# A change to a kernel

A Trainium2 kernel in raw Bass. Each change is traced through the code before it is run; then its result is given, and at the end why.

## The inputs

From the reference program:

~~~python
D_MODEL = 1024
BATCH = 1
SEQ = 512
DEPTH = 2
GRID_W = 64
CTX_LEN = 256
N_EVEN = (DEPTH + 1) // 2
N_ODD = DEPTH // 2
EPS = 1e-6
ROPE_BASE = 10000.0
RET_HEADS = 4
RET_DK = 128
RET_DV = 128
RET_CHUNK = 128
RET_QK = RET_HEADS * RET_DK
RET_VW = RET_HEADS * RET_DV
LRU_WIDTH = 512
LRU_BLOCKS = 8
LRU_BLOCK = LRU_WIDTH // LRU_BLOCKS
LRU_CONV = 4
LRU_C = 8.0
AB_SPLITS = (RET_QK, 2 * RET_QK, 2 * RET_QK + RET_VW, 2 * RET_QK + 2 * RET_VW,
             2 * RET_QK + 2 * RET_VW + LRU_WIDTH)
AB_IN = 2 * RET_QK + 2 * RET_VW + 2 * LRU_WIDTH
AB_MIX = RET_VW + LRU_WIDTH
MLA_HEADS = 16
MLA_NOPE = 64
MLA_ROPE = 32
MLA_V = 64
MLA_Q_RANK = 384
MLA_KV_RANK = 256
MLA_IN = MLA_Q_RANK + MLA_KV_RANK + MLA_ROPE
MLA_Q_BLOCK = 128
MLA_SCALE = (MLA_NOPE + MLA_ROPE) ** -0.5
MOE_GROUPS = 4
MOE_PER_GROUP = 8
MOE_EXPERTS = MOE_GROUPS * MOE_PER_GROUP
MOE_TOPK = 2
MOE_HIDDEN = 512
MOE_BLOCK = 128
kernel_name = 'hybrid_retention_rglru_mla_hmoe_dit'
~~~

The reference program's inputs, by name, type and shape:

~~~text
x: float32 [1, 512, 1024]
c: float32 [1, 1024]
ctx: float32 [1, 256, 1024]
c_ctx: float32 [1024]
ada_w: float32 [2, 1024, 6144]
ada_b: float32 [2, 6144]
norm_g: float32 [2, 2, 1024]
ab_w_in: float32 [1, 1024, 3072]
ab_w_out: float32 [1, 1024, 1024]
ret_decay_logit: float32 [1, 2, 4]
lru_conv_w: float32 [1, 4, 512]
lru_conv_b: float32 [1, 512]
lru_gate_w: float32 [1, 2, 2, 8, 64, 64]
lru_gate_b: float32 [1, 2, 2, 512]
lru_lambda: float32 [1, 2, 512]
mla_w_in: float32 [1, 1024, 672]
mla_q_norm_g: float32 [1, 384]
mla_kv_norm_g: float32 [1, 256]
mla_w_uq: float32 [1, 384, 1536]
mla_w_ukv: float32 [1, 256, 2048]
mla_w_out: float32 [1, 1024, 1024]
moe_group_w: float32 [2, 1024, 4]
moe_group_b: float32 [2, 4]
moe_expert_w: float32 [2, 1024, 32]
moe_expert_b: float32 [2, 32]
moe_w_gate: float32 [2, 32, 1024, 512]
moe_w_up: float32 [2, 32, 1024, 512]
moe_w_down: float32 [2, 32, 512, 1024]
final_norm_g: float32 [1024]
~~~

## The kernel

This version passes the check below. Parts that the changes do not touch are left out, as marked.

~~~python
import math
from contextlib import ExitStack
import numpy as np
import concourse.bass as bass
from concourse import mybir
F32 = mybir.dt.float32
I32 = mybir.dt.int32
ALU = mybir.AluOpType
ACT = mybir.ActivationFunctionType
AX = mybir.AxisListType.X
P = 128
DM = 1024
SEQ = 512
CTX = 256
TOK = CTX + SEQ
DEPTH = 2
KD = DM // P
CT = CTX // P
NT = TOK // P
# ... lines 20 to 22 left out
RH, RD = 4, 128
LW = 512
LT = LW // P
# ... lines 26 to 29 left out
AH, NOPE, ROPE, VD = 16, 64, 32, 64
# ... lines 31 to 33 left out
E = G * EPG
HID = 512
# ... lines 36 to 42 stand in the diff
    def __call__(self, ins):
        self.n += 1
        ins.then_inc(self.sem, 1)
        self.eng.wait_ge(self.sem, self.n)
class Scope:
    def __init__(self, nc, tag):
        self.nc, self.tag, self.stack, self.sems = nc, tag, ExitStack(), []
# ... lines 50 to 57 left out
    def sb(self, name, shape, dt=F32):
        return self.stack.enter_context(self.nc.sbuf_tensor(f"{self.tag}_{name}", shape, dt))
    def ps(self, name, shape, dt=F32):
        return self.stack.enter_context(self.nc.psum_tensor(f"{self.tag}_{name}", shape, dt))
    def sem(self, name):
        self.sems.append(self.nc.alloc_semaphore(f"{self.tag}_{name}"))
        return self.sems[-1]
# ... lines 65 to 67 left out
    V = nc.vector
# ... lines 69 to 88 left out
def carve(space):
    used = [0]
    def piece(_name, shape):
        size = math.prod(shape[1:])
        part = space[:, used[0]:used[0] + size]
        used[0] += size
        if len(shape) == 3:
            return part.rearrange("p (a b) -> p a b", a=shape[1])
        if len(shape) == 4:
            return part.rearrange("p (a b c) -> p a b c", a=shape[1], b=shape[2])
        return part
    return piece
class RowNorm:
    def __init__(self, nc, c, a, s, t0, x_ready, sb):
        self.nc, self.c, self.a, self.t0, self.x_ready, self.T = nc, c, a, t0, x_ready, NT - t0
        T = self.T
        self.g = sb("ng", [P, DM])
        self.junk = sb("njunk", [P, DM])
        self.ms, self.root, self.rstd, self.tmp = (s.sb(n, [P, T]) for n in ("nms", "nroot", "nrstd", "ntmp"))
        self.eps = s.sb("neps", [P, 1])
        self.g_ready, self.eps_set, self.sq_done, self.root_done = (
            s.sem(n) for n in ("norm_g_ready", "norm_eps_set", "norm_sq_done", "norm_root_done"))
# ... lines 111 to 125 left out
    def __init__(self, nc, c, a, s, layer, sub, t0, x_ready, h_out=None, sb=None, hT_free=None,
                 pairs=1, logits=None):
        sb = sb or s.sb
        super().__init__(nc, c, a, s, t0, x_ready, sb)
        self.layer, self.sub, self.h_out, self.hT_free = layer, sub, h_out, hT_free
        self.HB = 2
        self.streams = range(1 if t0 else 2)
        self.mb = sb("nmb", [P, len(self.streams), 2, DM])
        self.h = sb("nh", [P, self.HB, DM])
        self.pairs = pairs
        self.tp = [s.ps(f"ntp{i}", [P, 4, P]) for i in range(2 * pairs)]
        if logits is not None:
            self.lps = logits
            self.rw = sb("nrw", [P, KD, ROUTES])
            self.rb = sb("nrb", [P, ROUTES])
            self.rw_ready, self.lg_done, self.lg_out = (s.sem(n) for n in ("rw_ready", "lg_done", "lg_out"))
        self.m_ready, self.m_done, self.scaled, self.h_done, self.tr_done, self.ev_act, self.ev_dve = (
            s.sem(n) for n in ("norm_m_ready", "norm_m_done", "norm_scaled", "norm_h_done", "norm_tr_done", "norm_ev_act", "norm_ev_dve"))
        self.h_stored = [s.sem(f"norm_h_stored{i}") for i in range(self.HB)]
# ... lines 145 to 151 left out
        for st in self.streams:
# ... lines 153 to 156 left out
        a, layer = self.a, self.layer
# ... lines 158 to 185 left out
        V = self.nc.vector
# ... lines 187 to 190 left out
        for st in self.streams:
# ... lines 192 to 196 left out
        st = 1 if self.t0 + t < CT else 0
# ... lines 198 to 204 left out
    def shift(self, pool, t):
        st = 1 if self.t0 + t < CT else 0
        pool.wait_ge(self.scaled, t + 1)
        h = self.h[:, t % self.HB, :]
        self.nc.gpsimd.tensor_add(h, h, self.mb[:, st, 0, :]).then_inc(self.h_done, 1)
# ... lines 210 to 213 left out
        for half in range(2):
# ... lines 215 to 226 left out
    def second_half(self, eng, t, copy=None):
# ... lines 228 to 244 left out
        rows = a["ctx"][0, t * P:(t + 1) * P, :] if t < CT else a["x"][0, (t - CT) * P:(t - CT + 1) * P, :]
        eng.dma_start(c.X[:, t, :], rows).then_inc(ready[t], 16)
def ab_project(nc, c, a, k, hT, rows, u, yT, space):
    with Scope(nc, "abp") as s:
        S = 2
# ... lines 250 to 253 left out
        NC = NW + LT
        NB = NC + 4 * LT
# ... lines 256 to 265 left out
        R, I = ([RI[:, (2 * n + i) * TOK:(2 * n + i + 1) * TOK] for i in range(2)] for n in range(2))
        xc = s.sb("xc", [P, U_LEN])
# ... lines 268 to 274 stand in the diff
        t2 = gt[:, 0:L2 * RH * RD // 2].rearrange("p (t h n) -> p t h n", t=L2, h=RH)
        AC = 2048
        ROUNDS = DEPTH * 6 * DM // AC
# ... lines 278 to 290 left out
        scale, shift = s.sb("scale", [P, 2, KD]), s.sb("shift", [P, 2, KD])
# ... lines 292 to 299 left out
        gps = [(gates_ctx[:, g, :], gates_lat[g][:]) for g in range(2)]
# ... lines 301 to 325 left out
        ADA_AT = [2 + 7 * r + r // 4 + at for r in range(ROUNDS - 1) for at in (0, 1, 1, 2, 2, 3, 3, 4)]
# ... lines 327 to 342 left out
        def _(sp):
# ... lines 344 to 347 left out
            def ada_chunk(r, kk, buf, ready):
                l, cols = ada_columns(r)
                sp.dma_start(buf, a["ada_w"][l, :, cols].rearrange("(p k) n -> p k n", k=KD)[:, kk, :]).then_inc(ready, 16)
# ... lines 351 to 360 stand in the diff
            block_of(0)
# ... lines 362 to 368 left out
            for dg in range(4):
                for half in range(2):
                    src = a["lru_gate_w"][0, dg // 2, dg % 2].rearrange("(c b) i j -> b i c j", b=2)
# ... lines 372 to 377 stand in the diff
                    if n + S < len(BLOCKS_IN_ORDER):
                        sp.wait_ge(w_free, n + 1)
                        block_of(n + S)
                for n in range(len(ADA_AT)):
                    if ADA_AT[n] == i:
# ... lines 383 to 389 stand in the diff
                            sp.wait_ge(mod_done, r)
                            for st in range(2):
                                sp.dma_start(c.mods[st, l, cols].rearrange("(j n) -> j n", n=512),
                                             bias_rows(bias, st)).then_inc(stored, 16)
# ... lines 394 to 402 stand in the diff
# ... lines 403 to 421 left out
            for n, (b, lo) in enumerate((b, lo) for b in range(2) for lo in (0, L2)):
                pool.wait_ge(ev_act, C + (b + 1) * NT)
                xr = rows[:, b, CT + lo:CT + lo + L2, :].rearrange("p t (h two n) -> p t h two n", h=RH, two=2)
                x1, x2 = xr[:, :, :, 0, :], xr[:, :, :, 1, :]
# ... lines 426 to 659 left out
    def __init__(self, sync, early, gpsimd, vector, scalar, done):
        self.sync, self.early, self.gpsimd, self.vector, self.scalar, self.done = sync, early, gpsimd, vector, scalar, done
def small_tables(nc, a, k, s, lam, take, dm):
    NZ = 2 * RH + 2 * LT
    z, az, e, q, x2, acc = (take(n, [P, NZ]) for n in ("z", "az", "e", "q", "x2", "acc"))
# ... lines 665 to 667 left out
    ready, io, e_in, e_out, chain, lg_ready, xi_done, dm_done, dcols = (
        s.sem(n) for n in ("ready", "io", "e_in", "e_out", "tchain", "lg_ready", "xi_done", "dm_done", "dcols"))
# ... lines 670 to 690 left out
        link = Chain(dve, chain)
        V = nc.vector
# ... lines 693 to 710 left out
        link(V.scalar_tensor_tensor(out=k.sp[:], in0=acc[:], scalar=2.0, in1=z[:], op0=ALU.mult, op1=ALU.add))
# ... lines 712 to 735 left out
        st = s.sb("st", [P, 2, NT, RH, RD])
# ... lines 737 to 856 left out
        sg = rows[:, 3]
# ... lines 858 to 861 left out
        chain, root_done, r_done, tr, tr_ev, mm, x_done = (
            s.sem(n) for n in ("chain", "root_done", "r_done", "tr", "tr_ev", "mm", "x_done"))
        logits = tp[0][:].rearrange("p h n -> p (h n)")[:, 0:NT * ROUTES].rearrange("p (t n) -> p t n", t=NT)
        norm = NormModulate(nc, c, a, s, 0, 1, 0, lambda eng, t: eng.wait_ge(x_done, 2 * t + 2), c.h_rows,
                            logits=logits)
# ... lines 867 to 943 left out
    st = 1 if t0 + t < CT else 0
    for half in range(2):
# ... lines 946 to 951 left out
    for st in range(streams):
        sp.dma_start(gate[:, st], c.mods[st, layer:layer + 1, (sub * 3 + 2) * DM:(sub * 3 + 3) * DM]
                     .to_broadcast([P, DM])).then_inc(ready, 16)
def ab_layer(nc, c, a, k):
    with Scope(nc, "ab") as s:
        rows = s.sb("rows", [P, 4, NT, QK])
        yT = s.sb("yT", [P, LT, TOK])
        space = s.sb("w", [P, KD * DM])
# ... lines 960 to 963 left out
        gate = s.sb("gate", [P, 2, DM])
# ... lines 965 to 970 left out
def mla_latents(nc, c, a, hT, k):
    IN = QR + KVR + ROPE
    L = NT - CT
    with Scope(nc, "mlat") as s:
        w = k.w_in
        take = carve(k.QT[:].rearrange("p h n -> p (h n)"))
# ... lines 977 to 981 left out
# ... lines 982 to 988 stand in the diff
            s.sem(n) for n in ("g_ready", "mm", "ev", "sq", "root_done", "chain", "rows_done", "qtr",
# ... lines 990 to 1045 left out
        def _(dve):
# ... lines 1047 to 1052 left out
            for t in range(NT):
# ... lines 1054 to 1056 left out
                V.tensor_copy(p[:, t, QR:], ps[t % 2][:, 1, 0:KVR + ROPE]).then_inc(ev, 1)
# ... lines 1058 to 1069 stand in the diff
            link(V.tensor_scalar(ms[:], ms[:], EPS, None, ALU.add))
# ... lines 1071 to 1089 left out
def mla_heads(nc, c, a, k):
    L = NT - CT
# ... lines 1092 to 1096 left out
        cs = s.sb("cs", [P, 2, L, ROPE // 2])
        ta, tb = (s.sb(n, [P, AH, ROPE // 2]) for n in ("ta", "tb"))
        ps = [s.ps(f"ps{i}", [P, 512]) for i in range(8)]
        cs_ready, mm, chain, rot, kr_done = (s.sem(n) for n in ("cs_ready", "mm", "chain", "rot", "kr_done"))
# ... lines 1101 to 1183 left out
    L = NT - CT
# ... lines 1185 to 1192 left out
        space = [k.cqT[:].rearrange("p a b -> p (a b)"), k.ckT[:].rearrange("p a b -> p (a b)")]
# ... lines 1194 to 1306 left out
    L = NT - CT
# ... lines 1308 to 1312 left out
        mm, x_done, chain = (s.sem(n) for n in ("mm", "x_done", "chain"))
        logits = s.ps("logits", [P, L, ROUTES])[:]
        norm = NormModulate(nc, c, a, s, 1, 1, CT, lambda eng, t: eng.wait_ge(x_done, 2 * t + 2), c.h_rows,
                            carve(k.KT[:].rearrange("p h n -> p (h n)")), logits=logits)
# ... lines 1317 to 1369 left out
    k.V = s.sb("V", [P, NT, AH * VD])
# ... lines 1371 to 1376 left out
def mla_layer(nc, c, a, k):
    L = NT - CT
    with Scope(nc, "mlak") as s:
        k.gate = s.sb("gate", [P, 1, DM])
# ... lines 1381 to 1391 left out
            mla_output(nc, c, a, k)
class Routing:
    def __init__(self, gpsimd, tensor, vector, listed):
        self.gpsimd, self.tensor, self.vector, self.listed = gpsimd, tensor, vector, listed
def routing(nc, c, layer, t0, r, s, take, take_low, banks):
    T = NT - t0
    OVB = T * 2 - 1
    STEPS = T - 1
    NB = E + OVB
    g4 = [take("g4", [P, T, G]) for i in range(2)]
# ... lines 1402 to 1408 left out
    row, blk = (take(n, [P, 2 * T]) for n in ("row", "blk"))
    cnt, blocks, ends, starts, ioE, onesE = (take(n, [P, E]) for n in ("cnt", "blocks", "ends", "starts", "ioE", "onesE"))
    oute = take_low("oute", [P, OVB, E])
# ... lines 1412 to 1424 stand in the diff
                           allow_small_or_imprecise_dtypes=True).then_inc(io_ready, 1)
        index(iog, [[-1, G]], G)
        index(ioe, [[-1, EPG]], EPG)
# ... lines 1428 to 1435 stand in the diff
        for j in range(1, T):
            nc.tensor.matmul(pps[:, j:, :], c.ones[:], both[:, 0:T - j, :], start=False, stop=(j == T - 1))
        nc.tensor.matmul(cps, c.ones[:], both, start=True, stop=True).then_inc(pos_done, 1)
# ... lines 1439 to 1441 left out
        last.then_inc(list_done, 1)
# ... lines 1443 to 1449 stand in the diff
            link(V.tensor_tensor(tmp, vals, top.to_broadcast([P, T, n]), ALU.is_equal))
# ... lines 1451 to 1459 left out
        link(V.scalar_tensor_tensor(out=e8[3], in0=e8[1], scalar=-1e30, in1=e8[0], op0=ALU.mult, op1=ALU.add))
# ... lines 1461 to 1481 left out
        link(V.scalar_tensor_tensor(out=starts, in0=starts, scalar=float(E - 1), in1=ioE,
                                    op0=ALU.add, op1=ALU.subtract))
        link(V.tensor_tensor(block_of, hot, starts[:, None, :].to_broadcast([P, T, E]), ALU.mult))
        link(V.tensor_tensor(block_of, block_of, ioE[:, None, :].to_broadcast([P, T, E]), ALU.add))
        link(V.tensor_tensor(block_of, block_of, nb, ALU.add))
        link(V.scalar_tensor_tensor(out=pos, in0=nb, scalar=-float(CAP), in1=pos, op0=ALU.mult, op1=ALU.add))
        for of, into in ((pos, row), (block_of, blk)):
            flat = of.rearrange("p t e -> p (t e)")
            link(V.tensor_tensor(chosen, pick, flat[:, None, :].to_broadcast([P, 2, T * E]), ALU.mult))
            link(V.tensor_reduce(into, chosen.rearrange("p k (t e) -> p (k t) e", e=E), AX, ALU.add))
        V.tensor_tensor(row_hot, iop[:, None, :].to_broadcast([P, 2 * T, P]),
# ... lines 1493 to 1504 stand in the diff
        link(V.tensor_scalar(ove[:, 0:OVB], ove[:, 0:OVB], float(E - 1), None, ALU.min))
        link(V.tensor_copy(ove[:, OVB:OVB + 1], ends[:, E - 1:E]))
# ... lines 1507 to 1513 stand in the diff
    w.g = [s.sb(f"wg{i}", [P, KD, HID]) for i in range(slots)]
# ... lines 1515 to 1520 left out
    for buf, name in ((w.g, "moe_w_gate"), (w.u, "moe_w_up")):
# ... lines 1522 to 1527 left out
class Further:
    def __init__(self, sync, gpsimd, tensor, scalar, vector):
        self.sync, self.gpsimd, self.tensor, self.scalar, self.vector = sync, gpsimd, tensor, scalar, vector
# ... lines 1531 to 1544 stand in the diff
        num = asked(sp)
        with sp.If(num > 0):
            before.weights(sp)
            with sp.Fori(0, OVB) as b:
                with sp.If(b < num):
                    e = sp.value_load(r.more[0:1, bass.ds(b, 1)], min_val=0, max_val=E - 1)
# ... lines 1551 to 1558 stand in the diff
            before.rows(pool)
# ... lines 1560 to 1569 stand in the diff
        with pe.If(num > 0):
            with pe.Fori(0, OVB) as b:
                with pe.If(b < num):
                    pe.wait_ge(x_ready, b * 16 + 16)
# ... lines 1574 to 1594 left out
    def scalar(act):
        num = asked(act)
        with act.If(num > 0):
            with act.Fori(0, OVB) as b:
                with act.If(b < num):
                    act.wait_ge(gu, b + 1)
                    nc.scalar.activation(sg[:], gps[:], ACT.Silu).then_inc(sg_done, 1)
# ... lines 1602 to 1608 stand in the diff
                    nc.vector.tensor_copy(xT[:, 0:4, :], xps[0][:])
                    nc.vector.tensor_copy(xT[:, 4:8, :], xps[1][:]).then_inc(xt, 1)
# ... lines 1611 to 1615 left out
                    nc.vector.tensor_copy(y[:, 0:512], yps[0][:])
# ... lines 1617 to 1624 stand in the diff
        LOOPS = (E - 1) // S
# ... lines 1626 to 1631 stand in the diff
        space = c.hT[:].rearrange("p k n -> p (k n)")
        xg = [space[:, i * DM:(i + 1) * DM] for i in range(S)]
        take = carve(space[:, S * DM:])
        xT = take("xT", [P, KD, P])
        sg = take("sg", [P, HID])
        h = take("h", [P, HID])
        hT = take("hT", [P, HT_N, P])
        x_by = [x.rearrange("r (p k) -> r k p", k=KD) for x in xg]
        h_by = h.rearrange("r (k p two) -> r k two p", p=P, two=2)
        xps = [s.ps(f"xps{i}", [P, 4, P]) for i in range(2)]
        gps, ups = s.ps("gps", [P, HID]), s.ps("ups", [P, HID])
        hps = s.ps("hps", [P, HT_N, P])
        yps = [s.ps(f"yps{i}", [P, 512]) for i in range(2)]
# ... lines 1645 to 1676 stand in the diff
            with eng.Else():
                with eng.If(rows > Q):
                    work(H)
                with eng.Else():
                    work(Q)
        @block.sync
        def _(sp):
# ... lines 1684 to 1687 left out
            def turn(n, q, i):
                sp.wait_ge(gu_used, n + 1)
                load_gate_up(sp, a, layer, w, n + S, q)
                sp.wait_ge(d_used, n + 1)
                load_down(sp, a, layer, w, n + S, q)
# ... lines 1693 to 1699 left out
        def _(pool):
            route.gpsimd(pool)
            nc.gpsimd.memset(spare[:], 0.0)
            for x in xg:
# ... lines 1704 to 1719 stand in the diff
            pe.sem_inc(xg_free, S)
# ... lines 1721 to 1729 left out
            def turn(n, q, i, follow=True):
# ... lines 1731 to 1794 left out
        def _(act):
# ... lines 1796 to 1803 stand in the diff
            def turn(n, q, i, follow=True):
                rows = act.value_load(r.cnt[0:1, bass.ds(n, 1)], min_val=0, max_val=TOK)
                def silu(rows):
                    at = 0 if rows == P else H
                    act.wait_ge(gu_used, n + 1)
                    act.wait_ge(h_done, n + 1)
                    if rows == Q:
                        nc.scalar.activation(sg[H:P, 0:HC], gps[0:H, 0:HC], ACT.Silu).then_inc(sg_done, 1)
                        return
# ... lines 1813 to 1827 stand in the diff
                sized(act, rows, rows_out)
            x_copy(0, 0)
            with act.Fori(0, LOOPS) as i:
                for q in range(S):
                    turn(i * S + q, q, i)
# ... lines 1833 to 1840 stand in the diff
            dve.wait_ge(route.listed, 1)
            dve.sem_inc(xt_dve, 1)
# ... lines 1843 to 1849 left out
            def turn(n, q, i, follow=True):
                rows = dve.value_load(r.cnt[0:1, bass.ds(n, 1)], min_val=0, max_val=TOK)
                def hidden(rows):
                    at = 0 if rows == P else H
                    dve.wait_ge(gu_used, n + 1)
                    dve.wait_ge(sg_done, n + 1)
                    if rows == Q:
                        nc.vector.tensor_tensor(h[H:P, 0:HC], sg[H:P, 0:HC], ups[H:P, 0:HC], ALU.mult).then_inc(h_done, 1)
                        return
                    nc.vector.tensor_tensor(h[at:at + rows, :], sg[at:at + rows, :], ups[at:at + rows, :],
                                            ALU.mult).then_inc(h_done, 1)
                def rows_out(rows):
                    at = 0 if rows == P else H
                    dve.wait_ge(htr, n + 1)
                    if rows == Q:
                        nc.vector.tensor_copy(hT.rearrange("p (a b) r -> p b a r", b=2)[:, :, :, 0:Q],
                                              hps[:, 0:2, 0:H].rearrange("p b (a r) -> p b a r", a=2)).then_inc(ht_done, 1)
# ... lines 1867 to 1873 stand in the diff
                        return
                    nc.vector.tensor_copy(y[q][0:rows, 512:1024], yps[1][at:at + rows, :]).then_inc(y_dve, 1)
                sized(dve, rows, hidden)
                if follow:
                    x_copy(n + 1, (q + 1) % S)
                sized(dve, rows, rows_out)
            x_copy(0, 0)
            with dve.Fori(0, LOOPS) as i:
                for q in range(S):
                    turn(i * S + q, q, i)
# ... lines 1884 to 1894 stand in the diff
# ... lines 1895 to 1898 left out
        norm = FinalNorm(nc, c, a, s, t0, tile_done)
        block = s.block()
# ... lines 1901 to 1925 stand in the diff
            nc.scalar.activation(ex[:], r.eshift[:, 0:T], ACT.Exp).then_inc(exp_done, 1)
# ... lines 1927 to 1934 stand in the diff
# ... lines 1935 to 1937 left out
        def _(dve):
# ... lines 1939 to 1947 left out
            for t in range(T + 2):
                if t < T:
# ... lines 1950 to 1959 stand in the diff
# ... lines 1960 to 1964 left out
def combine_into_mla(nc, c, a, r, prefetch):
    T = NT
    layer = 0
# ... lines 1968 to 1974 stand in the diff
# ... lines 1975 to 1983 left out
        norm = RowNorm(nc, c, a, s, 0, lambda eng, t: eng.wait_ge(x_done, t + 1), s.sb)
        block = s.block()
        @block.sync
        def _(sp):
            for st in range(2):
                sp.dma_start(laid[2 * st * KD:(2 * st + 2) * KD, :],
# ... lines 1990 to 2014 stand in the diff
                    act.wait_ge(tr, 2 * (t - 2) + 2)
                nc.scalar.mul(xn[t % 2][:], c.X[:, t, :], norm.rstd[:, t:t + 1]).then_inc(scaled, 1)
# ... lines 2017 to 2044 left out
        def _(dve):
# ... lines 2046 to 2070 left out
            for t in range(T):
# ... lines 2072 to 2081 stand in the diff
            by_columns(0)
            by_columns(1)
        @block.tensor
        def _(pe):
            pe.wait_ge(laid_ready, 48)
            nc.tensor.transpose(cps[:].rearrange("p a k -> p (a k)"), laid[:], c.ident[0:5 * KD, 0:5 * KD]).then_inc(cols_tr, 1)
            for t in range(T):
                pe.wait_ge(scaled, t + 1)
                for half in range(2):
# ... lines 2091 to 2094 left out
                        last = nc.tensor.transpose(tp[2 * (t % 2) + half][:, j, :], xn[t % 2][:, kk * P:(kk + 1) * P], c.ident[:])
# ... lines 2096 to 2102 stand in the diff
    r.gshift = s.sb("gshift", [P, NT, G])
# ... lines 2104 to 2116 left out
class FinalNorm(RowNorm):
    def __init__(self, nc, c, a, s, t0, x_ready):
        super().__init__(nc, c, a, s, t0, x_ready, s.sb)
        self.o = s.sb("o", [P, self.T, DM])
        self.o_done, self.stored = s.sem("o_done"), s.sem("stored")
# ... lines 2122 to 2137 left out
    def shift(self, pool, t):
        pass
# ... lines 2140 to 2142 left out
def backbone(nc, a, out):
# ... lines 2144 to 2152 stand in the diff
        c.lg = s.sb("lg", [P, NT, ROUTES])
        c.ident, c.ones, c.before = (s.sb(n, [P, P]) for n in ("ident", "ones", "before"))
        c.x_ready = s.sem("x_ready")
# ... lines 2156 to 2158 left out
            k.sp = s1.sb("sp", [P, 2 * RH + 2 * LT])
# ... lines 2160 to 2204 left out
~~~

## The check

Each version is built for the chip and then run in the instruction-level simulator with its race detector on. The run must end, and the outputs must be finite and agree with the reference within bounds. A version can fail by a data race, a semaphore race, a deadlock, NaN or inf, wrong values, a read of memory that it has not written, or a refusal by the build. The simulator fills memory that was never written with NaN and refuses most reads of bytes that still belong to an earlier tile.

## Change 1, to the kernel above

~~~diff
--- before.py
+++ after.py
@@ -36,7 +36,8 @@
 HT_N = HID // P
 CAP = P
 ROUTES = G + E
-BLOCKS = E + 2 * NT - 1
+NONE = 4096
+SPARE = 2 * TOK
 class Chain:
     def __init__(self, eng, sem, base=0):
         self.eng, self.sem, self.n = eng, sem, base
@@ -268,7 +269,7 @@
         q = xc[:, 0:TOK]
         gt = s.sb("gt", [P, TOK])
         n4 = s.sb("n4", [P, 2 * LT])
-        zero = s.sb("zero", [P, DM // 4])
+        zero = s.sb("zero", [1, DM // 4])
         cs = s.sb("cs", [P, 2, NT - CT, RD // 2])
         L2 = (NT - CT) // 2
         t1 = s.sb("t1", [P, L2, RH, RD // 2])
@@ -351,10 +352,6 @@
             def ring_chunk(n):
                 if n < len(ADA_AT):
                     ada_chunk(1 + n // KD, n % KD, ada_ring[n % RING], ring_ready[n % RING])
-            def clear_slots(b):
-                lo = 0 if b >= E else P // 4
-                sp.dma_start(c.ys[b * P + lo:(b + 1) * P, :].rearrange("p (a n) -> p a n", a=4),
-                             zero[lo:, None, :].to_broadcast([P - lo, 4, DM // 4])).then_inc(z_stored, 16)
             load_rows(sp, c, a, x_in)
             for kk in range(KD):
                 ada_chunk(0, kk, ada_first[kk], first_ready[kk])
@@ -372,6 +369,8 @@
                     sp.dma_start(gw[half * LB:(half + 1) * LB, dg, :, half * LB:(half + 1) * LB],
                                  src[half]).then_inc(gw_ready, 16)
             sp.wait_ge(z_set, 1)
+            sp.dma_start(c.h_rows[TOK:TOK + 1, :].rearrange("p (a n) -> p a n", a=4),
+                         zero[:, None, :].to_broadcast([1, 4, DM // 4])).then_inc(z_stored, 16)
             for i in range(len(groups)):
                 if last_of_block(i):
                     n = BLOCKS_IN_ORDER.index(groups[i][0])
@@ -383,7 +382,6 @@
                         if n + RING < len(ADA_AT):
                             sp.wait_ge(ring_used, n + 1)
                             ring_chunk(n + RING)
-                        clear_slots(n)
                         if n % KD == KD - 1:
                             r = 1 + n // KD
                             l, cols = ada_columns(r)
@@ -394,9 +392,7 @@
                             sp.wait_ge(stored, 32 * r)
                             if r + 1 < ROUNDS:
                                 load_bias(sp, r + 1, bias, b_ready)
-            for b in range(len(ADA_AT), BLOCKS):
-                clear_slots(b)
-            sp.wait_ge(z_stored, 16 * BLOCKS)
+            sp.wait_ge(z_stored, 16)
         @block.gpsimd
         def _(pool):
             link = Chain(pool, pchain)
@@ -982,7 +978,7 @@
         root, rstd, tmp, width = (s.sb(n, [P, 2, NT]) for n in ("root", "rstd", "tmp", "width"))
         eps = s.sb("eps", [P, 1])
         cs = s.sb("cs", [P, 2, L, ROPE // 2])
-        ta, tb = s.sb("ta", [P, L, ROPE // 2]), s.sb("tb", [P, L, ROPE // 2])
+        ta, tb = take("ta", [P, L, ROPE // 2]), take("tb", [P, L, ROPE // 2])
         ps = [s.ps(f"ps{i}", [P, 2, 512]) for i in range(2)]
         tq, tk, tr_ = (s.ps(n, [P, 4, P]) for n in ("tq", "tk", "tr"))
         g_ready, mm, ev, sq, root_done, chain, rows_done, qtr, ktr, rtr, q_ev, k_ev, r_ev, set_ = (
@@ -1058,12 +1054,12 @@
             dve.wait_ge(g_ready, 48)
             x1, x2 = (p[:, CT:, QR + KVR + i * (ROPE // 2):QR + KVR + (i + 1) * (ROPE // 2)] for i in range(2))
             dve.wait_ge(ev, NT)
-            link(V.tensor_tensor(ta[:], x1, cs[:, 1], ALU.mult))
-            link(V.tensor_tensor(tb[:], x2, cs[:, 1], ALU.mult))
+            link(V.tensor_tensor(ta, x1, cs[:, 1], ALU.mult))
+            link(V.tensor_tensor(tb, x2, cs[:, 1], ALU.mult))
             link(V.tensor_tensor(x1, x1, cs[:, 0], ALU.mult))
             link(V.tensor_tensor(x2, x2, cs[:, 0], ALU.mult))
-            link(V.tensor_tensor(x1, x1, tb[:], ALU.subtract))
-            link(V.tensor_tensor(x2, x2, ta[:], ALU.add))
+            link(V.tensor_tensor(x1, x1, tb, ALU.subtract))
+            link(V.tensor_tensor(x2, x2, ta, ALU.add))
             dve.wait_ge(root_done, 2)
             link(V.reciprocal(rstd[:], root[:]))
             link(V.tensor_tensor(ms[:], ms[:], width[:], ALU.mult))
@@ -1412,13 +1408,14 @@
     ove = take("ove", [P, OVB + 1])
     iog, ioe = take("iog", [P, G]), take("ioe", [P, EPG])
     iob, iop = take("iob", [P, NB]), take("iop", [P, P])
-    tokid = take("tokid", [P, T])
+    rowid = take("rowid", [P, 2, T])
+    limit = take("limit", [P, 1])
     row_hot = take_low("row_hot", [P, 2 * T, P])
     blk_hot = take_low("blk_hot", [P, 2 * T, NB])
     pps, cps = (b[:, 0:T * E].rearrange("p (t e) -> p t e", t=T) for b in banks[0:2])
     lps = banks[2][:, 0:NB]
-    io_ready, m_done, pos_done, chain, hots_done, list_done, listed = (
-        s.sem(n) for n in ("io_ready", "m_done", "pos_done", "rchain", "hots_done", "list_done", "listed"))
+    io_ready, limit_set, m_done, pos_done, chain, hots_done, list_done, listed = (
+        s.sem(n) for n in ("io_ready", "limit_set", "m_done", "pos_done", "rchain", "hots_done", "list_done", "listed"))
     def gpsimd(pool):
         def index(out, pattern, base, mult=0):
             nc.gpsimd.iota(out, pattern=pattern, base=base, channel_multiplier=mult,
@@ -1428,8 +1425,12 @@
         index(ioE, [[1, E]], 0)
         index(iob, [[1, NB]], 0)
         index(iop, [[1, P]], 0)
-        index(tokid, [[P, T]], t0 * P, 1)
+        index(rowid, [[1, 2], [2 * P, T]], 2 * t0 * P - NONE, 2)
         nc.gpsimd.memset(onesE, 1.0).then_inc(io_ready, 1)
+        nc.gpsimd.memset(limit, float(NONE)).then_inc(limit_set, 1)
+        pool.wait_ge(limit_set, 1)
+        nc.gpsimd.affine_select(out=limit, in_=limit, compare_op=ALU.is_ge, fill=float(SPARE), base=P - 2,
+                                pattern=[[0, 1]], channel_multiplier=-1).then_inc(io_ready, 1)
     def tensor(pe):
         pe.wait_ge(m_done, 1)
         nc.tensor.matmul(pps, c.before[:], both, start=True, stop=(T == 1))
@@ -1443,7 +1444,7 @@
     def vector(dve):
         link = Chain(dve, chain)
         V = nc.vector
-        dve.wait_ge(io_ready, 7)
+        dve.wait_ge(io_ready, 8)
         gl, el = c.lg[:, 0:T, 0:G], c.lg[:, 0:T, G:]
         def first_hot(out, vals, top, order, tmp, best, n):
             link(V.tensor_reduce(top[:, :, 0], vals, AX, ALU.max))
@@ -1493,12 +1494,8 @@
                         row[:, :, None].to_broadcast([P, 2 * T, P]), ALU.is_equal).then_inc(hots_done, 1)
         link(V.tensor_tensor(blk_hot, iob[:, None, :].to_broadcast([P, 2 * T, NB]),
                              blk[:, :, None].to_broadcast([P, 2 * T, NB]), ALU.is_equal))
-        for k in range(2):
-            half = blk_hot[:, k * T:(k + 1) * T, :]
-            ins = V.tensor_tensor(half, half, tokid[:, :, None].to_broadcast([P, T, NB]), ALU.mult)
-            ins.then_inc(hots_done, 1) if k else link(ins)
-        link(V.scalar_tensor_tensor(out=r.slot[:, 0:2 * T], in0=blk, scalar=float(CAP), in1=row,
-                                    op0=ALU.mult, op1=ALU.add))
+        V.tensor_tensor(blk_hot, blk_hot, rowid.rearrange("p k t -> p (k t)")[:, :, None].to_broadcast([P, 2 * T, NB]),
+                        ALU.mult).then_inc(hots_done, 1)
         link(V.tensor_tensor(oute, ends[:, None, :].to_broadcast([P, OVB, E]),
                              iob[:, 0:OVB, None].to_broadcast([P, OVB, E]), ALU.is_le))
         link(V.tensor_reduce(ove[:, 0:OVB], oute, AX, ALU.add))
@@ -1507,7 +1504,8 @@
         link(V.tensor_copy(r.more[:, 0:OVB + 1], ove))
         link(V.tensor_copy(r.cnt[:], cnt))
         dve.wait_ge(list_done, 1)
-        V.tensor_copy(r.tok[:, 0:NB], lps).then_inc(listed, 1)
+        link(V.tensor_scalar(r.row[:, 0:NB], lps, float(NONE), limit[:, 0:1], ALU.add, ALU.min))
+        V.tensor_scalar(r.tok[:, 0:NB], r.row[:, 0:NB], 1, None, ALU.arith_shift_right).then_inc(listed, 1)
     return Routing(gpsimd, tensor, vector, listed)
 def expert_weights(s, slots):
     w = Box()
@@ -1531,14 +1529,13 @@
 def further_blocks(nc, c, a, layer, t0, r, s, buf, before):
     T = NT - t0
     OVB = T * 2 - 1
-    wg, wu, wd, idx, spare, xg, xT, sg, h, hT, y, xps, gps, ups, hps, yps = buf
+    wg, wu, wd, idx, idy, spare, xg, xT, sg, h, hT, y, xps, gps, ups, hps, yps = buf
     w_ready, idx_done, x_ready, xtr, xt, gu, sg_done, h_done, htr, ht, down, y_done, stored = (
         s.sem(n) for n in ("m_w_ready", "m_idx_done", "m_x_ready", "m_xtr", "m_xt", "m_gu", "m_sg_done", "m_h_done",
                            "m_htr", "m_ht", "m_down", "m_y_done", "m_stored"))
     wg_e = a["moe_w_gate"][layer].rearrange("e (k p) n -> e p k n", p=P)
     wu_e = a["moe_w_up"][layer].rearrange("e (k p) n -> e p k n", p=P)
     wd_e = a["moe_w_down"][layer].rearrange("e (k p) n -> e p k n", p=P)
-    ys = c.ys.rearrange("(b p) n -> b p n", p=P)
     def asked(eng):
         return eng.value_load(r.more[0:1, OVB:OVB + 1], min_val=0, max_val=OVB)
     def sync(sp):
@@ -1551,8 +1548,7 @@
                     sp.dma_start(wg[:], wg_e[bass.ds(e, 1)].rearrange("o p k n -> (o p) k n")).then_inc(w_ready, 16)
                     sp.dma_start(wu[:], wu_e[bass.ds(e, 1)].rearrange("o p k n -> (o p) k n")).then_inc(w_ready, 16)
                     sp.dma_start(wd[:], wd_e[bass.ds(e, 1)].rearrange("o p k n -> (o p) k n")).then_inc(w_ready, 16)
-                    sp.wait_ge(y_done, b + 1)
-                    sp.dma_start(ys[bass.ds(b + E, 1)].rearrange("o p n -> (o p) n"), y[:]).then_inc(stored, 16)
+                    sp.wait_ge(stored, b * 16 + 16)
     def gpsimd(pool):
         num = asked(pool)
         with pool.If(num > 0):
@@ -1560,10 +1556,14 @@
             with pool.Fori(0, OVB) as b:
                 with pool.If(b < num):
                     nc.gpsimd.tensor_copy(idx[:], r.tok[:, bass.ds(b + E, 1)]).then_inc(idx_done, 1)
-                    pool.wait_ge(idx_done, b + 1)
+                    nc.gpsimd.tensor_copy(idy[:], r.row[:, bass.ds(b + E, 1)]).then_inc(idx_done, 1)
+                    pool.wait_ge(idx_done, b * 2 + 2)
                     nc.gpsimd.tensor_tensor(spare[:], spare[:], spare[:], ALU.add)
-                    nc.gpsimd.indirect_dma_start(xg[:], None, c.h_rows[:, :],
-                                                 bass.IndirectOffsetOnAxis(idx[:], 0)).then_inc(x_ready, 16)
+                    nc.gpsimd.indirect_dma_start(xg[:], None, c.h_rows[:, :], bass.IndirectOffsetOnAxis(idx[:], 0),
+                                                 bounds_check=TOK, oob_is_err=False).then_inc(x_ready, 16)
+                    pool.wait_ge(y_done, b + 1)
+                    nc.gpsimd.indirect_dma_start(c.ys[:, :], bass.IndirectOffsetOnAxis(idy[:], 0), y[:], None,
+                                                 bounds_check=SPARE, oob_is_err=False).then_inc(stored, 16)
                     pool.wait_ge(stored, b * 16 + 16)
     def tensor(pe):
         num = asked(pe)
@@ -1602,7 +1602,6 @@
     def vector(dve):
         num = asked(dve)
         with dve.If(num > 0):
-            before.stores(dve)
             with dve.Fori(0, OVB) as b:
                 with dve.If(b < num):
                     dve.wait_ge(xtr, b + 1)
@@ -1617,8 +1616,8 @@
                     nc.vector.tensor_copy(y[:, 512:1024], yps[1][:]).then_inc(y_done, 1)
     return Further(sync, gpsimd, tensor, scalar, vector)
 class Before:
-    def __init__(self, weights, rows, stores):
-        self.weights, self.rows, self.stores = weights, rows, stores
+    def __init__(self, weights, rows):
+        self.weights, self.rows = weights, rows
 def experts(nc, c, a, layer, t0, r, w, prefetch):
     with Scope(nc, f"exp{layer}") as s:
         S = len(w.g)
@@ -1626,6 +1625,7 @@
         H, Q = P // 2, P // 4
         HC = HID // 2
         idx = [s.sb(f"idx{i}", [P, 1], I32) for i in range(S)]
+        idy = [s.sb(f"idy{i}", [P, 1], I32) for i in range(S)]
         y_space = s.sb("y", [P, S * DM])
         y = [y_space[:, i * DM:(i + 1) * DM] for i in range(S)]
         spare = s.sb("spare", [1, 1])
@@ -1645,32 +1645,20 @@
         route = routing(nc, c, layer, t0, r, s, carve(space[:, S * DM:]), carve(y_space[:]),
                         (gps, ups, hps[:].rearrange("p k n -> p (k n)")))
         x_ready = [s.sem(f"x_ready{i}") for i in range(S)]
-        y_free = [s.sem(f"y_free{i}") for i in range(S)]
-        (gu_used, d_used, idx_done, xg_set, xg_free, xt_act, xt_dve, xtr, sg_done, h_done, htr, ht_done,
-         y_act, y_dve) = (s.sem(n) for n in (
-             "gu_used", "d_used", "idx_done", "xg_set", "xg_free", "xt_act", "xt_dve", "xtr", "sg_done",
-             "h_done", "htr", "ht_done", "y_act", "y_dve"))
+        stored = [s.sem(f"stored{i}") for i in range(S)]
+        (gu_used, d_used, idx_done, idy_done, xg_set, xg_free, xt_act, xt_dve, xtr, sg_done, h_done, htr, ht_done,
+         y_act, y_dve, y_free) = (s.sem(n) for n in (
+             "gu_used", "d_used", "idx_done", "idy_done", "xg_set", "xg_free", "xt_act", "xt_dve", "xtr", "sg_done",
+             "h_done", "htr", "ht_done", "y_act", "y_dve", "y_free"))
         def all_used(sp):
             sp.wait_ge(gu_used, E)
             sp.wait_ge(d_used, E)
         def all_turned(pool):
             pool.wait_ge(xtr, E)
-        def all_stored(dve):
-            dve.wait_ge(y_free[0], 16 * (len(range(0, E, S)) + 1))
         more = further_blocks(nc, c, a, layer, t0, r, s,
-                              (w.g[0], w.u[0], w.d[0], idx[0], spare, xg[0], xT, sg, h, hT, y[0], xps, gps, ups, hps, yps),
-                              Before(all_used, all_turned, all_stored))
+                              (w.g[0], w.u[0], w.d[0], idx[0], idy[0], spare, xg[0], xT, sg, h, hT, y[0], xps, gps, ups, hps, yps),
+                              Before(all_used, all_turned))
         block = s.block()
-        ys = c.ys.rearrange("(b p) n -> b p n", p=P)
-        def turns(eng, turn):
-            with eng.Fori(0, LOOPS) as i:
-                for q in range(S):
-                    turn(i * S + q, q, i)
-            for n in range(LOOPS * S, E):
-                turn(n, n % S, n // S)
-        def by_rows(eng, n, work):
-            rows = eng.value_load(r.cnt[0:1, bass.ds(n, 1)], min_val=0, max_val=TOK)
-            sized(eng, rows, work)
         def sized(eng, rows, work):
             with eng.If(rows > H):
                 work(P)
@@ -1704,16 +1692,35 @@
                 nc.gpsimd.memset(x, 0.0).then_inc(xg_set, 1)
             pool.wait_ge(xg_set, S)
             pool.wait_ge(route.listed, 1)
-            def turn(n, q, i):
+            def gather(n, q):
                 pool.wait_ge(xg_free, n + 1)
                 nc.gpsimd.tensor_copy(idx[q][:], r.tok[:, bass.ds(n, 1)]).then_inc(idx_done, 1)
                 pool.wait_ge(idx_done, n + 1)
                 nc.gpsimd.tensor_tensor(spare[:], spare[:], spare[:], ALU.add)
-                def gather(rows):
-                    nc.gpsimd.indirect_dma_start(xg[q][0:rows, :], None, c.h_rows[:, :],
-                                                 bass.IndirectOffsetOnAxis(idx[q][0:rows, :], 0)).then_inc(x_ready[q], 16)
-                by_rows(pool, n, gather)
-            turns(pool, turn)
+                nc.gpsimd.indirect_dma_start(xg[q], None, c.h_rows[:, :], bass.IndirectOffsetOnAxis(idx[q][:], 0),
+                                             bounds_check=TOK, oob_is_err=False).then_inc(x_ready[q], 16)
+            def scatter(n, q, i):
+                nc.gpsimd.tensor_copy(idy[q][:], r.row[:, bass.ds(n, 1)]).then_inc(idy_done, 1)
+                pool.wait_ge(idy_done, n + 1)
+                nc.gpsimd.tensor_tensor(spare[:], spare[:], spare[:], ALU.add)
+                pool.wait_ge(y_act, n + 2)
+                pool.wait_ge(y_dve, n + 2)
+                nc.gpsimd.indirect_dma_start(c.ys[:, :], bass.IndirectOffsetOnAxis(idy[q][:], 0), y[q], None,
+                                             bounds_check=SPARE, oob_is_err=False).then_inc(stored[q], 16)
+                pool.wait_ge(stored[q], i * 16 + 16)
+                pool.sem_inc(y_free, 1)
+            LEAD = S + 1
+            for n in range(LEAD):
+                gather(n, n % S)
+            PAIRS = (E - LEAD) // S
+            with pool.Fori(0, PAIRS) as i:
+                for q in range(S):
+                    gather(i * S + (q + LEAD), (q + LEAD) % S)
+                    scatter(i * S + q, q, i)
+            for n in range(PAIRS * S, E):
+                if n + LEAD < E:
+                    gather(n + LEAD, (n + LEAD) % S)
+                scatter(n, n % S, n // S)
             more.gpsimd(pool)
         @block.tensor
         def _(pe):
@@ -1796,8 +1803,7 @@
             act.wait_ge(route.listed, 1)
             act.sem_inc(xt_act, 1)
             act.sem_inc(y_act, 1)
-            for free in y_free:
-                act.sem_inc(free, 16)
+            act.sem_inc(y_free, S)
             def x_copy(n, q):
                 act.wait_ge(xtr, n + 1)
                 nc.scalar.copy(xT[:, 0:4, :], xps[0][:]).then_inc(xt_act, 1)
@@ -1813,15 +1819,12 @@
                     nc.scalar.activation(sg[at:at + rows, :], gps[0:rows, :], ACT.Silu).then_inc(sg_done, 1)
                 def rows_out(rows):
                     act.wait_ge(d_used, n + 1)
-                    act.wait_ge(y_free[q], i * 16 + 16)
+                    act.wait_ge(y_free, n + 1)
                     if rows == Q:
                         nc.scalar.copy(y[q][0:Q, 0:HC], yps[0][0:Q, 0:HC])
                         nc.scalar.copy(y[q][0:Q, HC:2 * HC], yps[0][Q:2 * Q, 0:HC]).then_inc(y_act, 1)
                     else:
                         nc.scalar.copy(y[q][0:rows, 0:512], yps[0][0:rows, :]).then_inc(y_act, 1)
-                    act.wait_ge(y_act, n + 2)
-                    act.wait_ge(y_dve, n + 2)
-                    act.dma_start(ys[bass.ds(n, 1), 0:rows].rearrange("o p n -> (o p) n"), y[q][0:rows, :]).then_inc(y_free[q], 16)
                 sized(act, rows, silu)
                 if follow:
                     x_copy(n + 1, (q + 1) % S)
@@ -1833,8 +1836,6 @@
             for n in range(LOOPS * S, E):
                 turn(n, n % S, n // S, follow=n + 1 < E)
             more.scalar(act)
-            for q in range(S):
-                act.wait_ge(y_free[q], 16 * (len(range(q, E, S)) + 1))
         @block.vector
         def _(dve):
             route.vector(dve)
@@ -1867,7 +1868,7 @@
                     else:
                         nc.vector.tensor_copy(hT[:, :, 0:rows], hps[:, :, 0:rows]).then_inc(ht_done, 1)
                     dve.wait_ge(d_used, n + 1)
-                    dve.wait_ge(y_free[q], i * 16 + 16)
+                    dve.wait_ge(y_free, n + 1)
                     if rows == Q:
                         nc.vector.tensor_copy(y[q][0:Q, 2 * HC:3 * HC], yps[1][H:H + Q, 0:HC])
                         nc.vector.tensor_copy(y[q][0:Q, 3 * HC:4 * HC], yps[1][H + Q:P, 0:HC]).then_inc(y_dve, 1)
@@ -1884,11 +1885,18 @@
             for n in range(LOOPS * S, E):
                 turn(n, n % S, n // S, follow=n + 1 < E)
             more.vector(dve)
+def load_pairs(eng, c, t0, t, y_pair, x_done, got):
+    n = len(y_pair)
+    if t >= n:
+        eng.wait_ge(x_done, t - n + 1)
+    rows = c.ys[2 * (t0 + t) * P:2 * (t0 + t + 1) * P, :].rearrange("(p k) n -> p (k n)", k=2)
+    eng.dma_start(y_pair[t % n][:], rows).then_inc(got[t % n], 16)
 def combine(nc, c, a, layer, t0, r, prefetch=None):
     T = NT - t0
     with Scope(nc, f"comb{layer}") as s:
         YB = 3
-        y = [[s.sb(f"y{b}{k}", [P, DM]) for k in range(2)] for b in range(YB)]
+        y_pair = [s.sb(f"y{b}", [P, 2 * DM]) for b in range(YB)]
+        y = [[pair[:, k * DM:(k + 1) * DM] for k in range(2)] for pair in y_pair]
         got = [s.sem(f"got{b}") for b in range(YB)]
         weighed, x_done, chain = s.sem("weighed"), s.sem("x_done"), s.sem("chain")
         gate = s.sb("gate", [P, 1 if t0 else 2, DM])
@@ -1901,25 +1909,15 @@
         @block.sync
         def _(sp):
             load_gates(sp, c, gate, gate_ready, layer, 1, 1 if t0 else 2)
-            sp.wait_ge(got[0], 32)
+            sp.wait_ge(got[0], 16)
             norm.load(sp)
             if prefetch:
                 prefetch(sp)
             norm.store(sp)
         @block.gpsimd
         def _(pool):
-            for t in range(T + 1):
-                if t < T:
-                    if t >= YB:
-                        pool.wait_ge(x_done, t - YB + 1)
-                    for k in range(2):
-                        nc.gpsimd.indirect_dma_start(y[t % YB][k][:], None, c.ys[:, :],
-                                                     bass.IndirectOffsetOnAxis(r.slot[:, k * T + t:k * T + t + 1], 0)
-                                                     ).then_inc(got[t % YB], 16)
-                if t >= 3:
-                    norm.shift(pool, t - 3)
-            for t in range(T - 2, T):
-                norm.shift(pool, t)
+            for t in range(T):
+                load_pairs(pool, c, t0, t, y_pair, x_done, got)
         @block.scalar
         def _(act):
             nc.scalar.activation(r.gshift[:, 0:T, :], r.gshift[:, 0:T, :], ACT.Exp).then_inc(exp_done, 1)
@@ -1927,8 +1925,8 @@
             act.wait_ge(w_done, 1)
             for t in range(T + 2):
                 if t < T:
-                    act.wait_ge(got[t % YB], 32 * (t // YB + 1))
-                    nc.scalar.mul(y[t % YB][0][:], y[t % YB][0][:], r.w[:, 0, t:t + 1]).then_inc(weighed, 1)
+                    act.wait_ge(got[t % YB], 16 * (t // YB + 1))
+                    nc.scalar.mul(y[t % YB][0], y[t % YB][0], r.w[:, 0, t:t + 1]).then_inc(weighed, 1)
                 if 1 <= t <= T:
                     norm.square(act, t - 1)
                 if t >= 2:
@@ -1950,10 +1948,10 @@
                     st = 1 if t0 + t < CT else 0
                     y0, y1 = y[t % YB]
                     dve.wait_ge(weighed, t + 1)
-                    link(V.scalar_tensor_tensor(out=y0[:], in0=y1[:], scalar=r.w[:, 1, t:t + 1], in1=y0[:],
+                    link(V.scalar_tensor_tensor(out=y0, in0=y1, scalar=r.w[:, 1, t:t + 1], in1=y0,
                                                 op0=ALU.mult, op1=ALU.add))
-                    link(V.tensor_tensor(y0[:], y0[:], gate[:, st, :], ALU.mult))
-                    V.tensor_tensor(c.X[:, t0 + t, :], c.X[:, t0 + t, :], y0[:], ALU.add).then_inc(x_done, 1)
+                    link(V.tensor_tensor(y0, y0, gate[:, st, :], ALU.mult))
+                    V.tensor_tensor(c.X[:, t0 + t, :], c.X[:, t0 + t, :], y0, ALU.add).then_inc(x_done, 1)
                 if t == 1:
                     norm.prepare(dve)
                 if 1 <= t <= T:
@@ -1968,7 +1966,8 @@
     PARTS = ((1, 0, CTX), (0, CTX, SEQ))
     with Scope(nc, f"comb{layer}") as s:
         YB = 3
-        y = [[s.sb(f"y{b}{k}", [P, DM]) for k in range(2)] for b in range(YB)]
+        y_pair = [s.sb(f"y{b}", [P, 2 * DM]) for b in range(YB)]
+        y = [[pair[:, k * DM:(k + 1) * DM] for k in range(2)] for pair in y_pair]
         got = [s.sem(f"got{b}") for b in range(YB)]
         gate = s.sb("gate", [P, 2, DM])
         gs, ex = s.sb("gs", [P, T]), s.sb("ex", [P, T])
@@ -1990,25 +1989,20 @@
                              c.mods[st, 1, 0:2 * DM].rearrange("(k p) -> k p", p=P)).then_inc(laid_ready, 16)
             sp.dma_start(laid[4 * KD:, :], a["norm_g"][1, 0].rearrange("(k p) -> k p", p=P)).then_inc(laid_ready, 16)
             load_gates(sp, c, gate, gate_ready, layer, 1, 2)
-            sp.wait_ge(got[0], 32)
+            sp.wait_ge(got[0], 16)
             prefetch(sp)
         @block.gpsimd
         def _(pool):
             for t in range(T):
-                if t >= YB:
-                    pool.wait_ge(x_done, t - YB + 1)
-                for k in range(2):
-                    nc.gpsimd.indirect_dma_start(y[t % YB][k][:], None, c.ys[:, :],
-                                                 bass.IndirectOffsetOnAxis(r.slot[:, k * T + t:k * T + t + 1], 0)
-                                                 ).then_inc(got[t % YB], 16)
+                load_pairs(pool, c, 0, t, y_pair, x_done, got)
         @block.scalar
         def _(act):
             nc.scalar.activation(r.gshift[:, 0:T, :], r.gshift[:, 0:T, :], ACT.Exp).then_inc(exp_done, 1)
             nc.scalar.activation(ex[:], r.eshift[:, 0:T], ACT.Exp).then_inc(exp_done, 1)
             act.wait_ge(w_done, 1)
             def weigh(t):
-                act.wait_ge(got[t % YB], 32 * (t // YB + 1))
-                nc.scalar.mul(y[t % YB][0][:], y[t % YB][0][:], r.w[:, 0, t:t + 1]).then_inc(weighed, 1)
+                act.wait_ge(got[t % YB], 16 * (t // YB + 1))
+                nc.scalar.mul(y[t % YB][0], y[t % YB][0], r.w[:, 0, t:t + 1]).then_inc(weighed, 1)
             def scale(t):
                 act.wait_ge(rstd_done, t + 1)
                 if t >= 2:
@@ -2072,10 +2066,10 @@
                 st = 1 if t < CT else 0
                 y0, y1 = y[t % YB]
                 dve.wait_ge(weighed, t + 1)
-                link(V.scalar_tensor_tensor(out=y0[:], in0=y1[:], scalar=r.w[:, 1, t:t + 1], in1=y0[:],
+                link(V.scalar_tensor_tensor(out=y0, in0=y1, scalar=r.w[:, 1, t:t + 1], in1=y0,
                                             op0=ALU.mult, op1=ALU.add))
-                link(V.tensor_tensor(y0[:], y0[:], gate[:, st, :], ALU.mult))
-                V.tensor_tensor(c.X[:, t, :], c.X[:, t, :], y0[:], ALU.add).then_inc(x_done, 1)
+                link(V.tensor_tensor(y0, y0, gate[:, st, :], ALU.mult))
+                V.tensor_tensor(c.X[:, t, :], c.X[:, t, :], y0, ALU.add).then_inc(x_done, 1)
                 if t >= 1:
                     inverse(t - 1)
             inverse(T - 1)
@@ -2096,7 +2090,7 @@
                     last.then_inc(tr, 1)
 def routed(s):
     r = Box()
-    r.slot = s.sb("slot", [P, 2 * NT], I32)
+    r.row = s.sb("row", [P, E + 2 * NT], I32)
     r.tok = s.sb("tok", [P, E + 2 * NT], I32)
     r.more = s.sb("more", [P, 2 * NT], I32)
     r.cnt = s.sb("cnt", [P, E], I32)
@@ -2144,9 +2138,8 @@
     c = Box()
     c.out = out
     c.mods = nc.dram_tensor("mods", (2, DEPTH, 6 * DM), F32, kind="Internal").ap()
-    c.h_rows = nc.dram_tensor("h_rows", (TOK, DM), F32, kind="Internal").ap()
-    slots = (E + 2 * NT - 1) * P
-    c.ys = nc.dram_tensor("ys", (slots, DM), F32, kind="Internal").ap()
+    c.h_rows = nc.dram_tensor("h_rows", (TOK + 1, DM), F32, kind="Internal").ap()
+    c.ys = nc.dram_tensor("ys", (SPARE + 1, DM), F32, kind="Internal").ap()
     with Scope(nc, "all") as s:
         c.X = s.sb("X", [P, NT, DM])
         c.hT = s.sb("hT", [P, KD, TOK])
~~~

### Trace

1. Hunks in order.
   - Constants: `BLOCKS` goes; `NONE = 4096` and `SPARE = 2 * TOK` = 1536 arrive.
   - `ab_project`: `zero` shrinks to one partition. The `clear_slots` DMAs go, and one DMA fills `h_rows[TOK]`. `z_stored` is now awaited at 16.
   - `mla_latents`: `ta`, `tb` come from `take` over `k.QT`.
   - `routing`: `tokid` becomes `rowid`, `limit` and `limit_set` are new, `io_ready` is awaited at 8, `r.row` is written and `r.tok` is derived from it.
   - `further_blocks`: gains `idy`, a bounded gather and a scatter on gpsimd.
   - `experts`: a scatter replaces the Activation-queue stores. `stored[q]` is new, and `y_free` becomes one counter.
   - Both combines: a plain pair load replaces the two gathers, and `got` counts 16.
   - `routed` and DRAM: `slot` becomes `row`, `h_rows` has 769 rows and `ys` has 1537.

2. Zero row. `sp.wait_ge(z_set, 1)` precedes a DMA from `zero[:, None, :].to_broadcast([1, 4, DM // 4])`, which is 4 x 256 = 1024 elements, one row of `h_rows`. One DMA gives 16, and the closing wait is 16. Row 768 is not a token row, since the tokens are 0 to 767. This closes.

3. `ta`, `tb` are now access patterns, and the printed uses drop `[:]`. They take 2 x 4 x 16 = 128 floats of `k.QT`. The other pieces of that carve are left out, so its total cannot be formed. Each is written by a linked multiply before the subtract or add reads it.

4. Index arithmetic. `index(rowid, [[1, 2], [2 * P, T]], 2 * t0 * P - NONE, 2)` gives 2(t0·128 + t·128 + p) + k − 4096. The order k, t matches `chosen.rearrange("p k (t e) -> p (k t) e", e=E)`. The list matmul leaves row − 4096 in a filled slot and 0 in an empty one. Adding 4096 gives the row, or 4096. `limit` keeps 4096 where 126 − p >= 0, so p = 0..126, and holds 1536 at p = 127. An empty slot is therefore 4096, except that on partition 127 it is 1536. Shifting right by one gives 2048 or 768. With bounds 768 and 1536, the 127th lane always stays in bounds and the other empty lanes are dropped. All the numbers are exact in fp32.

5. Routing counts. Pool increments `io_ready` for iog, ioe, ioE, iob, iop, rowid, onesE and the select, which is eight. The `limit` memset is awaited before the in-place select. `hots_done` still receives two increments, one from `row_hot` and one from the multiply. `link` waits for `r.row` before the shift reads it, and `listed` follows, so readers of both tables are covered. VectorE reads one PSUM tensor plus a pointer scalar, which the Trainium skill's PSUM page permits.

6. Which `S`? For layer 0, T = 6, OVB = 11 and NB = 43. The low carve needs 384 + 352 + 1536 + 516 = 2788 floats of `y_space`, so S >= 3. The space in `hT` is 6144 floats, and S·1024 + 1024 + 3·512 <= 6144 gives S <= 3. So S = 3 and LEAD = 4.

7. Pool loop. PAIRS = 28 // 3 = 9. The prologue gathers 0..3. At i = 0, q = 0 comes gather 4 in slot 1, then scatter 0. At i = 4, q = 1 comes gather 17 in slot 2, then scatter 13 in slot 1, waiting `stored[1]` at 80. The loop ends with gather 30 and scatter 26. The tail issues gather 31, scatter 27, then scatters 28..31. Each expert is gathered once and scattered once, and the `stored` counts match n // 3.

8. Could the lead of four deadlock? Gather 3 wants `xg_free` at 4, which is S = 3 plus one transpose group. Gather n + 4 needs expert n + 1's group, which the following-turn scheme prepares in turn n. Before that, the evacuations need only scatters up to about n − 4 through `y_free`. Pool has already completed those. No cycle appears in the printed code.

9. Is `y_free` a semaphore race? Activation adds 3 at the start. Pool adds 1 only after `y_act` and `y_dve` reach n + 2, hence after Activation passed its own increment and wait. The wait for n = 3 at 4 needs 3 plus Pool's first. `idy[q]` is rewritten only after `stored`, and `idx[q]` only after `xg_free`. This closes.

10. Further blocks. The dropped `before.stores` is replaced by order: Pool finishes all main scatters, each with a `stored` wait, before the first further gather. DVE's write of `y[0]` descends from that gather through `x_ready`. At b = 1 the gather follows `stored` at 16. `idx_done` at 2b + 2 counts two copies. This closes.

11. Now the scatter source. The old store read `y[q][0:rows, :]`, and the new one passes `y[q]`, all 128 rows. Writers of a turn with rows <= 64 fill only `y[q][0:rows]`. Who wrote row 127? The index there is 1536, in bounds, so those bytes really are read and sent. In layer 0 the low carve covers floats 0..2787 of `y_space`, so `y[2]` (2048..3071) has been written only in its columns 0..739. Columns 740..1023 of row 127 have no printed writer unless the first turn of slot 2 took more than 64 rows.

12. Is that turn small? There are 1536 choices over 32 experts, an average of 48. Layer 1 has 1024 choices, an average of 32. There the low carve is 256 + 224 + 1024 + 312 = 1816 floats, so `y[1]` from column 792 and all of `y[2]` are unwritten by routing. Three separate first turns would have to exceed 64 rows to avoid it, which is unlikely.

13. Is there an initialising write? The memsets printed in `experts` are `spare` and each `xg`. DVE's lines after `dve.sem_inc(xt_dve, 1)` are left out, so a memset there cannot be excluded. The earlier version had no reason for one, because it stored only 0:rows. The value goes only to `ys[1536]`, which `load_pairs` does not read (its last row is 1535). It would not change the answer, but the check names the read itself.

14. Combine. `load_pairs` views 256 rows as 128 x 2048, with the pair k in halves. For t = 3 it waits `x_done` at 1 before reusing buffer 0, and `got` at 16·(t // 3 + 1) matches. `norm.shift` is `pass` for `FinalNorm`, so its removal loses nothing. All token rows of `ys` were scattered earlier.

15. Space. `row` replaces `slot` for 176 − 48 = 128 bytes, plus three `idy`. At the expert stage, weights 147456, X 24576, hT 24576 and y 12288 make 208896 against about 212992. Further tables of roughly 3.1 KB (`lg` 864, three squares 1536, routing about 700) seem to fit. The remaining scope is left out.

16. Weighing: the ordering, counts and indices close. The open fault is step 11, a scatter that reads row 127 of a `y` slot with no writer in this tile. It is met at layer 0's expert 2 if that expert has at most 64 rows. Whether the left-out lines or older bytes hide it is uncertain. The forecast is a read of unwritten memory, with a pass nearly as likely.

Verdict before the run: it reads memory that it has not written, or goes out of bounds (chance of passing: 46 in 100).

### Result

The version read memory that it had not written, or went out of bounds.

~~~text
RuntimeError: Attempt to read data for sbuf tensor exp1_y (id: 157) accessed memory that's potentially conflicting with
  - mlawo_wo (line 60, 
~~~

## Trying a fix

Steps 11 and 12 found it: `exp1_y` is layer 1's `y_space`, whose unwritten bytes still count as `mlawo_wo`'s; the message is cut after line 60. Every byte needs one write before routing borrows the tile; narrowing the scatter would lose lane 127.

~~~diff
--- before.py
+++ after.py
@@ -1647,4 +1647,5 @@
         x_ready = [s.sem(f"x_ready{i}") for i in range(S)]
         stored = [s.sem(f"stored{i}") for i in range(S)]
+        y_set = s.sem("y_set")
         (gu_used, d_used, idx_done, idy_done, xg_set, xg_free, xt_act, xt_dve, xtr, sg_done, h_done, htr, ht_done,
          y_act, y_dve, y_free) = (s.sem(n) for n in (
@@ -1839,4 +1840,6 @@
         @block.vector
         def _(dve):
+            nc.vector.memset(y_space[:], 0.0).then_inc(y_set, 1)
+            dve.wait_ge(y_set, 1)
             route.vector(dve)
             dve.wait_ge(route.listed, 1)
~~~

The memset covers all of `y_space`, and VectorE waits for it before routing writes its tables there. `listed` then orders Activation's writes after it, and `y_act` and `y_dve` order the scatter. Unused rows hold zeros or finite tables and reach only `ys[1536]`. No memory is added, only one semaphore. The risk is a second fault in layer 1 or the last combine that the early stop hid; that seems less likely than a pass. Chance of passing: 82 in 100.

The patched version passed the check.

The run confirms that the patch cures the fault for the check with the bounded scatter kept; the patched version was not run on a chip. By the printed bounds only row 127 of a short turn is sent without a writer, though the cut message does not show which rows were refused. The try's "zeros or finite tables" leaves out that an unused row may also hold the output of an earlier, longer turn of its slot. VectorE now clears all of `y_space` before its own routing steps, though only the pieces from `take_low` must come later; Pool's index tables do not wait for the clearing.

## Why change 1 failed

With few exceptions a read may take only bytes that have been written in its own tile; most reads of bytes that still belong to an earlier tile are refused. The rule comes from the check. Before the change the store's source, `y[q][0:rows, :]`, kept to it: it took exactly the partitions that the turn had filled, so what routing left unwritten in `y_space` was never read. By the code, the stale lane lands only in `ys[1536]`, while the combine reads rows 0 to 1535.

On a chip. Only the checker objects to this; by the code and the pages no harm to the result on a chip follows (not run).

The trace in hindsight. The forecast was right, and step 11 decided it: the whole-slot source. Recounted and holding: 2788 and 1816 scratch columns, S = 3, 9 pairs, 208896 bytes. Step 16 put the first meeting at layer 0's expert 2 only on condition of at most 64 rows; the run stopped in layer 1, and why layer 0 did not stop it is not shown. The doubt in step 13 is settled: no earlier write of all of `y_space` protected the read in layer 1. The patched version's pass bears out the closings of steps 9 and 14 as far as the check reaches, and that of step 10 only if a further block ran, which is not shown. Step 8 leans on left-out tensor lines, step 15 on left-out allocations and step 12 on average expert loads.

To carry over. When a store of `0:rows` becomes a bounded scatter of a whole tile, find a writer for each lane of the source, including a spare lane whose value nobody uses.
